# A change to a kernel

A Trainium2 kernel in raw Bass. Each change is traced through the code before it is run; then its result is given, and at the end why.

## The inputs

From the reference program:

~~~python
D_MODEL = 1024
BATCH = 1
SEQ = 256
DEPTH = 2
EPS = 1e-6
GLA_HEADS = 4
GLA_DK = 128
GLA_DV = 256
GLA_GATE_RANK = 16
GLA_GATE_TAU = 16.0
GLA_CHUNK = 64
GLA_PROJ = GLA_HEADS * (2 * GLA_DK + 2 * GLA_DV) + GLA_GATE_RANK
SWA_HEADS = 16
SWA_KV_HEADS = 4
SWA_GROUP = SWA_HEADS // SWA_KV_HEADS
SWA_HEAD_DIM = 64
SWA_WINDOW = 128
SWA_BLOCK = 128
ROT_DIM = SWA_HEAD_DIM // 4
ROPE_THETA = 500000.0
PEER_HEADS = 8
PEER_N_KEYS = 128
PEER_EXPERTS = PEER_N_KEYS * PEER_N_KEYS
PEER_TOPK = 16
PEER_QDIM = 256
PEER_BLOCK = 128
DEPTH_2 = 1
RET_HEADS = 4
RET_DK = 256
RET_DV = 256
RET_CHUNK = 128
MLA_HEADS = 8
MLA_NOPE = 128
MLA_ROPE = 64
MLA_V = 128
MLA_Q_LORA = 384
MLA_KV_LORA = 256
ATTN_BLOCK = 128
ROPE_THETA_2 = 10000.0
N_GROUPS = 4
EXPERTS_PER_GROUP = 8
TOP_K = 2
D_EXPERT = 256
RET_QK_W = RET_HEADS * RET_DK
RET_V_W = RET_HEADS * RET_DV
MLA_V_W = MLA_HEADS * MLA_V
IN_W = sum(SPLITS)
_drawn_inputs = setup_inputs
def setup_inputs(seed=0):
    out = dict(first_inputs(seed))
    for name, value in second_inputs(seed + 1).items():
        if name != "x":
            out[name + "_2"] = value
    return out
def setup_inputs(seed=0):
    import zlib
    import numpy as np
    out = dict(_drawn_inputs(seed))
    spreads = {}
    factors = {'norm_g': 3.077,
     'gla_b_g2': 3.75,
     'gla_norm_g': 5.56,
     'kv_mod_b': 4.792,
     'kv_norm_g': 8.0,
     'swa_sinks': 6.986,
     'norm1_2': 7.397,
     'norm2_2': 4.484,
     'q_norm_2': 8.0,
     'kv_norm_2': 8.0,
     'b_grp_2': 8.0,
     'b_exp_2': 6.089,
     'final_norm_2': 2.844}
    for name, (base, spread) in spreads.items():
        noise = np.random.default_rng([zlib.crc32(name.encode()), seed]).standard_normal(out[name].shape)
        drawn = base * np.exp(spread * noise) if base else spread * noise
        out[name] = __import__('jax').numpy.asarray(drawn.astype(out[name].dtype))
    for name, factor in factors.items():
        out[name] = (out[name] * factor).astype(out[name].dtype)
    return out
~~~

## The kernel

This version passes the check below. Parts that the changes do not touch are left out, as marked.

~~~python
from contextlib import ExitStack
import numpy as np
import concourse.bass as bass
from concourse import mybir
F32 = mybir.dt.float32
F32R = mybir.dt.float32r
I32 = mybir.dt.int32
U32 = mybir.dt.uint32
ALU = mybir.AluOpType
ACT = mybir.ActivationFunctionType
AX = mybir.AxisListType
P = 128
D = 1024
T = 256
DC = D // P
TT = T // P
# ... lines 17 to 20 left out
SH, SKV, SHD = 16, 4, 64
PH, NK, TOPK = 8, 128, 16
# ... lines 23 to 26 left out
NE = NG * EG
HG = 4
NEG = -1.0e30
# ... lines 30 to 40 stand in the diff
V_FIRST = 16
N_V = NK
V_ROWS = 3 * NK // 2
# ... lines 44 to 49 left out
MODS_DOWN = ((56, 88), (104, 136))
MODS_UP = (((40, 56), (88, 104)), ((136, 152),))
UP_ROWS = 16
UP_FROM = tuple(NK - 2 * UP_ROWS * len(segs) for segs in MODS_UP)
UP_DONE = tuple(UP_ROWS * sum(len(segs) for segs in MODS_UP[:l]) for l in range(3))
MODS_MOE = (152, 160)
BLOCKS = TT * 2
STEPS = NE + BLOCKS - 1
# ... lines 58 to 60 left out
SPLIT = [(name, k) for name, first, last in
# ... lines 62 to 75 left out
N_SLOTS = sum(n for _, n in STREAM)
# ... lines 77 to 85 left out
def offsets(table):
    at, out = 0, {}
# ... lines 88 to 109 left out
def shape_constants():
# ... lines 111 to 115 left out
    c["iota"] = np.tile(r, (P, 1))
# ... lines 117 to 154 left out
        for jb, lo in ((0, 0), (1, P)):
# ... lines 156 to 158 left out
    c["slots"] = np.tile(np.arange(BLOCKS * P), (P, 1))
# ... lines 160 to 163 left out
def block_program(nc, stream, vecs, xin, pos, wg2, subk, consts, consts_g, consts_s, consts2, consts_e, out):
    ctx = ExitStack()
    with ctx:
        def sb(name, shape, dt=F32):
            return ctx.enter_context(nc.sbuf_tensor(name, shape, dt))
        ring_all = sb("ring", [P, RING, CH])
        ring = [ring_all[:, i, :] for i in range(RING)]
        xT = sb("xT", [P, DC, T])
        hT = sb("hT", [P, DC, T])
        modv = sb("modv", [P, 160])
# ... lines 174 to 180 left out
        rs = sb("rs", [P, T])
        mean = sb("mean", [P, 4, T])
        route = mean[:, 0:3, :]
# ... lines 184 to 192 stand in the diff
        ARENA = NK * T
        N_LOADS = 5
        ROUTE_TILE = 56
        arena_at = nc.sbuf_base
        arena = sb("arena", [P, ARENA])
        def rounded(name, at, n):
            return nc.alloc_sbuf_tensor_at(name, [P, n], F32R, offset=arena_at + 4 * at)[:, :]
        bank = [ctx.enter_context(nc.psum_tensor(f"bank{i}", [P, 512], F32)) for i in range(8)]
        root = bank[6][:, T:2 * T]
        def V(name):
            return vec[:, VO[name][0]:VO[name][1]]
        def C(name):
            return cst[:, CO[name][0]:CO[name][1]]
        ident, ones, iota = C("ident"), C("ones"), C("iota")
        one_col = C("cols")[:, 4:5]
# ... lines 208 to 219 left out
        def sem(name):
            if name not in sems:
                sems[name] = ctx.enter_context(nc.semaphore(name))
            return sems[name]
        counts = {}
        def signal(name):
            counts[name] = counts.get(name, 0) + 1
            return sem(name)
        def signalled(name):
            return counts[name]
# ... lines 230 to 239 left out
        def head_rows(h, heads):
            per = heads // DC
# ... lines 242 to 245 left out
        ring_free = sem("ring_free")
        up_landed = [sem(f"up_landed{i}") for i in range(2)]
# ... lines 248 to 265 left out
        G, R, A, S, M, E, B, G2 = (Bag() for _ in range(8))
# ... lines 267 to 305 left out
        W = arena[:, 0:NK * T].rearrange("p (i t) -> p i t", i=NK)
# ... lines 307 to 315 left out
        S.k = ph(4 * T).rearrange("p (c t) -> p c t", c=4)
        S.v = ph(TT * 512).rearrange("p (a n) -> p a n", a=2)
        S.q = ph(8 * T).rearrange("p (c t) -> p c t", c=8)
        S.tmp = ph(T)
        S.cst = ph(NCS)
        S.h = ph(8 * T).rearrange("p (c t) -> p c t", c=8)
        S.mask, S.perm = S.cst[:, 0:384], S.cst[:, 384:384 + P]
# ... lines 323 to 365 left out
        E.upto, E.before = rope_c[:, 0:NE], rope_c[:, NE:2 * NE]
# ... lines 367 to 371 left out
        E.row = rope_s[:, 180:180 + STEPS]
        E.steps = rs[:, 0:5 * 36].bitcast(I32).rearrange("p (r s) -> p r s", r=5)
        UP_ROW, DOWN_ROW, BLOCK_NO, SLOT_AT, GATE_AT = range(5)
        E.slots = mean[:, 1:4, :].rearrange("p a t -> p (a t)")[:, CEO["slots"][0]:CEO["slots"][1]]
# ... lines 376 to 378 left out
        E.first = rounded("e_first", 18 * CH, CH).rearrange("p (a s) -> p a s", a=2)
        E.sort = rounded("e_sort", 19 * CH, CH).rearrange("p (a s) -> p a s", a=2)
        E.back = a_parts[:, :, :, :].rearrange("p x a t -> p (x a) t")
# ... lines 382 to 409 left out
        def v_used(sp, n, c, it=0):
# ... lines 411 to 426 left out
        def mod_parts(seg):
            if seg == MODS_GLA:
                return [arena[:, 2 * CH + i * P:2 * CH + (i + 1) * P] for i in range(24)]
            if seg == MODS_MOE:
                return [arena[:, ARENA - 3 * CH + i * P:ARENA - 3 * CH + (i + 1) * P] for i in range(8)]
            return [hT[:, 4 + i, 0:P] for i in range(4)]
        def first_buffer(i):
            return arena[:, 5 * CH + (i % 2) * CH:5 * CH + (i % 2 + 1) * CH]
        def first_part(i):
            return arena[:, 7 * CH + i * P:7 * CH + (i + 1) * P]
# ... lines 437 to 443 stand in the diff
            def slots(it, lo, hi):
                for k in range(lo, hi):
                    s = (at + k) % RING
                    sp.wait_ge(ring_free, it * RING + (at + k + 1))
                    sp.dma_start(ring[s][:, :], stream[it * RING + (main_row(at) + k)]).then_inc(landed[s], 16)
# ... lines 449 to 468 stand in the diff
                if RING <= i < RING + FIRST_MODS:
                    m = i - RING
                    if m in DIRECT_MODS:
                        sp.wait_ge(sem("first_direct"), DIRECT_MODS.index(m) + 1)
                    else:
                        sp.wait_ge(sem("first_product"), SUMMED_MODS.index(m) + 1)
# ... lines 475 to 477 left out
            def loads(first, last):
                whole = (last - first) // RING
                row = main_row(first)
                with sp.Fori(0, whole) as r:
                    for s in range(RING):
                        slot_ = (first + s) % RING
# ... lines 484 to 487 left out
            def mod_load(seg, m):
                j = mod_number(m)
                if m >= seg[0] + 2:
                    sp.wait_ge(sem("mod_made"), j - 1)
                sp.dma_start(mod_buffers(seg)[j % 2], stream[mod_row(m)]).then_inc(mod_landed[j % 2], 16)
            def loads_with_mods(first, last, seg, m, at):
                for i in range(first, last):
                    load(i)
                    for _ in range(at.count(i)):
                        mod_load(seg, m)
                        m += 1
                return m
# ... lines 500 to 514 stand in the diff
                for c in range(V_FIRST, V_FIRST + DRING):
                    if c % DRING < DRING - RING:
                        sp.wait_ge(sem(f"{n}_gated"), RING * (c % DRING + 1))
                    else:
                        v_used(sp, n, c - DRING)
                    v_load(c)
# ... lines 521 to 537 left out
            at = [8, 10, 14, gla + 1] + [gla + 2 + 3 * i // 2 for i in range(14)] + [gla + 27] * 6
# ... lines 539 to 570 left out
            row = step_row(UP_ROW, 1)
            for u in (2, 3):
                up_load(u, bass.ds(row, 4))
            row = step_row(UP_ROW, 2)
# ... lines 575 to 579 left out
            for p in range(3, STEPS):
                row = step_row(UP_ROW, p)
# ... lines 582 to 584 left out
                row = step_row(DOWN_ROW, p - 1)
# ... lines 586 to 589 left out
            row = step_row(DOWN_ROW, STEPS - 1)
# ... lines 591 to 817 left out
        def peer_pe(pe, l):
# ... lines 819 to 822 left out
            for a in range(TT):
                for h in range(PH):
# ... lines 825 to 829 left out
                    for half in range(2):
                        mm = pe.matmul(t[:, half * NK:(half + 1) * NK], R.q[:, 2 * h + half, a * P:(a + 1) * P],
                                       R.subk[:, half, :], start=True, stop=True)
# ... lines 833 to 835 left out
            up_pe(pe, l, 0, ROUTE_TILE)
            pe.wait_ge(sem(f"{n}_picked"), TT)
            for a in range(TT):
# ... lines 839 to 881 stand in the diff
                        w = w_parts[half % HALVES]
                        for q in range(4):
                            ws = slice(q * P, (q + 1) * P)
                            for i, (wp, hp) in enumerate(((0, 0), (0, 1), (1, 0))):
                                mm = pe.matmul(bank[k][:, 0:T], w[:, wp, ws], h_parts[:, hp, 4 * j + q, :],
                                               start=(j == 0 and q == 0 and i == 0),
                                               stop=(j == 1 and q == 3 and i == 2))
                                if j == 0 and q == 0 and i == 0:
                                    mm.then_inc(ring_free, 1)
                        mm.then_inc(sem(f"{n}_half_free"), 1)
                    if rows is not None and k % 2:
                        i = k // 2
                        pe.wait_ge(sem("up_made"), it * 2 + (UP_DONE[l] + UP_ROWS * rows + i + 1))
                        column(pe, bank[7][:, bass.ds(it * 2 + (UP_ROWS * rows + i), 1)], up_part(i)).then_inc(sem("up_column"), 1)
# ... lines 896 to 901 stand in the diff
                          start=False, stop=False, skip_group_check=True)
            with pe.Fori(0, NK // 16) as it:
                for k in range(16):
                    for e in range(2):
                        half = 2 * k + e
                        pe.wait_ge(sem(f"{n}_low"), it * 32 + (2 * NK + half + 1))
# ... lines 908 to 940 left out
        def attention_pe(pe, n, heads, vcols, vtok):
            def turned(h):
# ... lines 943 to 961 left out
        def swa_pe(pe):
# ... lines 963 to 981 left out
            def scores(h, t):
                c, rows = h // 2, slice((h % 2) * SHD, (h % 2 + 1) * SHD)
# ... lines 984 to 1345 left out
        def peer_act(act, l):
            n = f"p{l}"
            evict_split(act, evictions(act, f"peer{l}_q", f"{n}_q", lambda j: R.q[:, j, :], 16))
            base = MO[f"peer{l}_u"][0]
            def high(i_k, count, landing, table):
                slot_ = (table + i_k) % RING
                act.wait_ge(landed[slot_], landing)
                for j in range(2):
                    half = 2 * i_k + j
# ... lines 1355 to 1363 stand in the diff
                for h in range(PH):
                    copy_act(act, R.s[:, a, 2 * h:2 * h + 2, :], f"{n}_s{a}{h}",
                             lambda t: t[:, 0:2 * NK].rearrange("p (g n) -> p g n", g=2))
# ... lines 1367 to 1400 stand in the diff
                for j in range(2):
                    half = 2 * k + j
                    act.wait_ge(sem(f"{n}_parts_free"), it * 32 + (half + 1))
# ... lines 1404 to 1410 stand in the diff
                               ACT.Copy).then_inc(sem(f"{n}_ahigh"), 1)
            for k in range(16):
                down_high(k)
            with act.Fori(0, NK // 16 - 1) as it:
# ... lines 1415 to 1435 left out
        def attention_copies_act(act, n, heads, split):
            def out(h):
                act.wait_ge(full_sem(f"{n}_o{h}"), filled(f"{n}_o{h}"))
                rows, c = head_rows(h, heads)
# ... lines 1440 to 1463 left out
        def mix_act(act):
# ... lines 1465 to 1486 left out
            at = work.index(next(of for of in work if of[0] == ("gate_r", 0)))
            first, second = work[at][1], work[at + 1][1]
# ... lines 1489 to 1533 left out
            def high(u):
                act.wait_ge(sem(f"v_landed{u % RAWS}"), V_LANDED[0] + 16 * (u // RAWS + 1))
                if u >= PARTED:
                    act.wait_ge(sem("e_half"), u - PARTED + 1)
                for s in (slice(0, 2), slice(2, 4)):
                    act.activation(E.hl[u % PARTED][:, 0, s, :], E.raw[:, u % RAWS, s, :], ACT.Copy).then_inc(sem("e_high"), 1)
# ... lines 1540 to 1635 left out
            dve.tensor_tensor(t, r, r, ALU.mult).then_inc(signal("dve_step"), 1)
            dve.wait_ge(sem("dve_step"), signalled("dve_step"))
            dve.scalar_tensor_tensor(t, t, -0.5, m, ALU.mult, ALU.mult).then_inc(signal("dve_step"), 1)
            dve.wait_ge(sem("dve_step"), signalled("dve_step"))
            dve.scalar_tensor_tensor(r if out is None else out, t, 1.5, r, ALU.add, ALU.mult).then_inc(signal("dve_step"), 1)
            dve.wait_ge(sem("dve_step"), signalled("dve_step"))
# ... lines 1642 to 1654 left out
            dve.tensor_scalar(w, mean[:, 0, :], EPS, None, ALU.mult).then_inc(signal("dve_step"), 1)
            dve.wait_ge(sem("dve_step"), signalled("dve_step"))
# ... lines 1657 to 1664 left out
            dve.wait_ge(sem("dve_step"), signalled("dve_step"))
# ... lines 1666 to 1670 left out
                dve.tensor_copy(h_parts[:, 0, cs, :], src[:, cs, :]).then_inc(signal("dve_step"), 1)
                dve.wait_ge(sem("dve_step"), signalled("dve_step"))
# ... lines 1673 to 1677 left out
            dve.tensor_copy(h_parts[:, 0, 0:4, :], A.o[:, 0:4, :]).then_inc(signal("dve_step"), 1)
            dve.wait_ge(sem("dve_step"), signalled("dve_step"))
# ... lines 1680 to 1705 left out
                dve.tensor_scalar(tmp, r, lim, step, op, ALU.mult).then_inc(signal("dve_step"), 1)
                dve.wait_ge(sem("dve_step"), signalled("dve_step"))
                dve.tensor_tensor(r, r, tmp, ALU.add).then_inc(signal("dve_step"), 1)
                dve.wait_ge(sem("dve_step"), signalled("dve_step"))
            dve.tensor_scalar(r, r, PI_IN, -PI_IN, ALU.min, ALU.max).then_inc(signal("dve_step"), 1)
            dve.wait_ge(sem("dve_step"), signalled("dve_step"))
# ... lines 1712 to 1726 left out
                    dve.tensor_tensor(buf[:, 0:w], buf[:, 0:w], buf[:, w:2 * w], ALU.add).then_inc(signal("dve_step"), 1)
                    dve.wait_ge(sem("dve_step"), signalled("dve_step"))
# ... lines 1729 to 1732 left out
            dve.tensor_tensor(modv[:, 0:FIRST_MODS], t[:, 0:FIRST_MODS], V("mod_b")[:, 0:FIRST_MODS], ALU.add).then_inc(free_sem("mod"), 1)
# ... lines 1734 to 1738 left out
            dve.tensor_tensor(modv[:, at], tile_of(f"mods{g}")[:, 0:8], V("mod_b")[:, at], ALU.add).then_inc(free_sem(f"mods{g}"), 1)
# ... lines 1740 to 1744 left out
            dve.tensor_copy(ang, posi).then_inc(signal("dve_step"), 1)
            dve.wait_ge(sem("dve_step"), signalled("dve_step"))
            dve.tensor_scalar(ang, ang, inv, None, ALU.mult).then_inc(signal("dve_step"), 1)
            dve.wait_ge(sem("dve_step"), signalled("dve_step"))
            dve.tensor_scalar(k.bitcast(I32), ang, 1.0 / TWO_PI, None, ALU.mult).then_inc(signal("dve_step"), 1)
            dve.wait_ge(sem("dve_step"), signalled("dve_step"))
            dve.tensor_copy(kf, k.bitcast(I32)).then_inc(signal("dve_step"), 1)
            dve.wait_ge(sem("dve_step"), signalled("dve_step"))
            for c in (C1, C2, C3):
                dve.scalar_tensor_tensor(ang, kf, -c, ang, ALU.mult, ALU.add).then_inc(signal("dve_step"), 1)
                dve.wait_ge(sem("dve_step"), signalled("dve_step"))
            wrap(dve, ang, kf)
            dve.tensor_scalar(rope_s[:, :], ang, 1.0, None, ALU.mult).then_inc(signal("dve_step"), 1)
            dve.wait_ge(sem("dve_step"), signalled("dve_step"))
            dve.tensor_scalar(rope_c[:, :], ang, TWO_PI / 4, None, ALU.add).then_inc(signal("dve_step"), 1)
            dve.wait_ge(sem("dve_step"), signalled("dve_step"))
# ... lines 1761 to 1763 left out
            dve.tensor_scalar(rope_s[:, :], rope_s[:, :], sign, None, ALU.mult).then_inc(signal("dve_step"), 1)
            dve.wait_ge(sem("dve_step"), signalled("dve_step"))
        def gains_dve(dve, which):
            for i, g, at in which:
                dve.scalar_tensor_tensor(gain[:, i, :], modv[:, at:at + 8], 1.0, V(g), ALU.add, ALU.mult).then_inc(signal("dve_step"), 1)
            dve.wait_ge(sem("dve_step"), signalled("dve_step"))
        def exp_dve(dve, dst, x, tmp, tmp2):
            k = tmp.bitcast(I32)
            dve.tensor_scalar(k, x, 1.0 / LN2, None, ALU.mult).then_inc(signal("dve_step"), 1)
            dve.wait_ge(sem("dve_step"), signalled("dve_step"))
            dve.tensor_copy(tmp2, k).then_inc(signal("dve_step"), 1)
            dve.wait_ge(sem("dve_step"), signalled("dve_step"))
            dve.scalar_tensor_tensor(x, tmp2, -LN2_HI, x, ALU.mult, ALU.add).then_inc(signal("dve_step"), 1)
# ... lines 1777 to 1793 left out
        def gla_dve(dve):
# ... lines 1795 to 1838 left out
            for n in range(NCH - 1):
                for h in range(GH):
# ... lines 1841 to 1845 left out
                    else:
                        ins = dve.scalar_tensor_tensor(new, G.st[:, h, n % 2, :], G.dec[:, h, n:n + 1], t[:, 0:GDV],
# ... lines 1848 to 1852 left out
            for h in range(GH):
                dve.wait_ge(sem("g_sq"), h + 1)
                ins = dve.tensor_tensor(G.o[:, 2 * h:2 * h + 2, :], bank[4 + h][:, :].rearrange("p (e t) -> p e t", e=2),
# ... lines 1856 to 1874 left out
                    dve.tensor_tensor(G.o[:, 2 * h:2 * h + 2, :], G.o[:, 2 * h:2 * h + 2, :],
                                      r[:, h % 2:h % 2 + 1, :].broadcast_to([P, 2, T]), ALU.mult).then_inc(signal("g_y"), 1)
            for g in (3, 4):
# ... lines 1878 to 1910 stand in the diff
            values_p = bank[7][:, TOPK:TOPK + 256].rearrange("p (g k) -> p g k", g=16)
            parts_dve(dve, n, f"{l}b")
            for j in range(2, 16):
                split_lows(dve, f"peer{l}_q", j)
            dve.tensor_copy(iota16, iota[:, 0:TOPK]).then_inc(signal("dve_step"), 1)
            dve.wait_ge(sem("dve_step"), signalled("dve_step"))
            for a in range(TT):
# ... lines 1918 to 2008 left out
                dve.tensor_tensor(w3, w3,
                                            R.sum[:, 8:16].unsqueeze(2).broadcast_to([P, PH, TOPK]), ALU.mult).then_inc(signal(f"{n}_picked"), 1)
                dve.wait_ge(sem(f"{n}_picked"), signalled(f"{n}_picked"))
            for a in range(TT):
                dve.wait_ge(sem("turned"), TT * l + a + 1)
# ... lines 2014 to 2057 stand in the diff
                    dve.wait_ge(sem(f"{n}_high"), it * 32 + (2 * NK + half + 1))
                    w = d_parts[half % DHALVES]
                    dve.tensor_tensor(w[:, 1, :], v_slot(l, k)[:, j * 512:(j + 1) * 512],
                                      w[:, 0, :].bitcast(F32), ALU.subtract).then_inc(sem(f"{n}_low"), 1)
                dve.wait_ge(sem(f"{n}_ahigh"), it * 16 + (k + 1))
                dve.tensor_tensor(a_parts[:, k % 2, 1, :], W[:, bass.ds(it * 16 + k, 1), :].rearrange("p i t -> p (i t)"),
                                  a_parts[:, k % 2, 0, :].bitcast(F32), ALU.subtract).then_inc(sem(f"{n}_gated"), 1)
# ... lines 2065 to 2072 left out
            lo, hi = MODS_DOWN[l]
# ... lines 2074 to 2261 left out
        def moe_dve(dve):
# ... lines 2263 to 2301 left out
            def step(ins):
                ins.then_inc(signal("dve_step"), 1)
                dve.wait_ge(sem("dve_step"), signalled("dve_step"))
# ... lines 2305 to 2372 left out
            def low(u):
                for i, s in enumerate((slice(0, 2), slice(2, 4))):
                    dve.wait_ge(sem("e_high"), 2 * u + i + 1)
                    ins = dve.tensor_tensor(E.hl[u % PARTED][:, 1, s, :], E.raw[:, u % RAWS, s, :],
                                            E.hl[u % PARTED][:, 0, s, :].bitcast(F32), ALU.subtract)
                ins.then_inc(sem("e_low"), 1)
            def hidden(p):
                at = dve.value_load(E.steps[0:1, GATE_AT, p:p + 1], min_val=0, max_val=BLOCKS * NE - 1)
# ... lines 2381 to 2406 left out
            def y_low(c):
                cs = slice(c * P, (c + 1) * P)
                dve.wait_ge(sem("e_yhigh"), c + 1)
                dve.tensor_tensor(E.yp[1][:, :, cs], E.y[:, :, cs], E.yp[0][:, :, cs].bitcast(F32), ALU.subtract).then_inc(sem("e_ylow"), 1)
# ... lines 2411 to 2413 left out
            for c in range(DC):
                if c + 3 < DC:
                    y_low(c + 3)
# ... lines 2417 to 2442 stand in the diff
            c2_b = cact[:, 8:16].unsqueeze(2).broadcast_to([P, DC, P])
            for lo, hi, c in ((0, 2, c_b), (2, 8, c2_b if l else c_b)):
                with pool.Fori(0, hi - lo) as it:
                    for i in range(4):
                        j = j0 + 4 * lo + i
                        mod_pool(pool, seg, i, j, c, it)
        def moe_pool(pool):
            for a in range(TT):
                for h in range(2):
                    tile, ds = f"e_xt{a}{h}", slice(h * 512, (h + 1) * 512)
# ... lines 2453 to 2455 left out
            for u in range(2):
                for i, s in enumerate((slice(0, 2), slice(2, 4))):
                    pool.wait_ge(sem("e_high"), 2 * u + i + 1)
                    ins = pool.tensor_tensor(E.hl[u][:, 1, s, :], E.raw[:, u, s, :], E.hl[u][:, 0, s, :].bitcast(F32), ALU.subtract)
# ... lines 2460 to 2465 left out
            for p in range(1, STEPS):
                at = pool.value_load(E.steps[0:1, SLOT_AT, p:p + 1], min_val=0, max_val=(BLOCKS - 1) * P)
# ... lines 2468 to 2475 left out
        def mod_pool(pool, seg, i, j, c_b, it=None):
            buf, part = mod_buffers(seg)[j % 2], mod_parts(seg)[i % len(mod_parts(seg))]
            b3 = buf.rearrange("p (k n) -> p k n", k=DC)
            step = lambda k: 3 * j + k if it is None else it * 12 + (3 * j + k)
# ... lines 2480 to 2623 left out
~~~

## The check

Each version is built for the chip and then run in the instruction-level simulator with its race detector on. The run must end, and the outputs must be finite and agree with the reference within bounds. A version can fail by a data race, a semaphore race, a deadlock, NaN or inf, wrong values, a read of memory that it has not written, or a refusal by the build. The simulator fills memory that was never written with NaN and refuses most reads of bytes that still belong to an earlier tile.

## Change 1, to the kernel above

~~~diff
--- before.py
+++ after.py
@@ -30,11 +30,9 @@
 LOW = -3.0e38
 RING = 4
 HALVES = 4
-TURN = 16
-GROUPS = TURN // 4
-SCALED_G = (0, 2)
-PICKED_G = (1, 3)
-RELU_G = 3
+GROUP = 4
+GROUPS = T // GROUP
+TABLE_TILE = NK - GROUPS
 CH = 1024
 DHALVES = 8
 DRING = 8
@@ -184,9 +182,9 @@
         h_parts = sb("h_parts", [P, 2, DC, T], F32R)
         w_all = sb("w_parts", [P, HALVES, 2, CH // 2], F32R)
         w_parts = [w_all[:, i, :, :] for i in range(HALVES)]
-        hot1 = hT[:, :, :].rearrange("p s (k n) -> p (s k) n", k=2)
-        hot2 = h_parts[:, 0, :, :].rearrange("p s (k n) -> p (s k) n", k=2)
         a_parts = sb("a_parts", [P, 2, 2, T], F32R)
+        hot1 = hT[:, 4:8, :].rearrange("p s (k n) -> p (s k) n", k=2)
+        hot2 = a_parts[:, :, :, :].rearrange("p x a t -> p (x a t)").rearrange("p (s n) -> p s n", n=P)
         spare = h_parts[:, :, :, :].rearrange("p a c t -> p (a c t)")
         d_parts = [w_parts[i][:, :, :] for i in range(HALVES)]
         d_parts += [spare[:, i * CH:(i + 1) * CH].rearrange("p (a n) -> p a n", a=2) for i in range(DHALVES - HALVES)]
@@ -437,7 +435,7 @@
         def mod_number(m):
             return m - FIRST_MODS - sum(hi - lo for segs in MODS_UP for lo, hi in segs if m >= hi)
         def up_buffer(i):
-            return hT[:, 4 * i:4 * i + 4, :].rearrange("p c t -> p (c t)")
+            return hT[:, 2 * i:2 * i + 2, :].rearrange("p c t -> p (c t)")
         def up_part(i):
             return rs[:, i * P:(i + 1) * P]
         def up_loads(sp, l):
@@ -449,20 +447,21 @@
             for n, (lo, hi) in enumerate(MODS_UP[l]):
                 at = MO[f"peer{l}_u"][0] + UP_FROM[l] + 2 * UP_ROWS * n
                 row, done = mod_row(lo), UP_DONE[l] + UP_ROWS * n
-                for i in range(2):
-                    if n == 0:
-                        sp.wait_ge(ring_free, at - RING)
-                    if done:
-                        sp.wait_ge(sem("up_made"), done - 1 + i)
-                    sp.dma_start(up_buffer(i), stream[row + 3 * i]).then_inc(up_landed[i], 16)
                 if n == 0:
                     slots(-1, 0, RING)
+                for k in range(4):
+                    r, i = k // 2, k % 2
+                    slots(0, k, k + 1)
+                    if done + r:
+                        sp.wait_ge(sem("up_made" if i else "up_half"), done + r)
+                    sp.dma_start(up_buffer(i), stream[row + 3 * r, :, i * 512:(i + 1) * 512]).then_inc(up_landed[i], 16)
                 with sp.Fori(0, UP_ROWS // 2 - 1) as it:
-                    for i in range(2):
-                        slots(it, 2 * i, 2 * i + 2)
-                        sp.wait_ge(sem("up_made"), it * 2 + (done + i + 1))
-                        sp.dma_start(up_buffer(i), stream[it * 6 + (row + 3 * (i + 2))]).then_inc(up_landed[i], 16)
-                slots(UP_ROWS // 2 - 1, 0, RING)
+                    for k in range(4):
+                        r, i = k // 2, k % 2
+                        slots(it, RING + k, RING + k + 1)
+                        sp.wait_ge(sem("up_made" if i else "up_half"), it * 2 + (done + 2 + r))
+                        sp.dma_start(up_buffer(i), stream[it * 6 + (row + 3 * (2 + r)), :, i * 512:(i + 1) * 512])\
+                          .then_inc(up_landed[i], 16)
         @block.sync
         def _(sp):
             def load(i, row=None):
@@ -500,15 +499,15 @@
             def v_loads(l):
                 n, base, seg = f"p{l}", SO[f"peer{l}_v"][0], MODS_DOWN[l]
                 j0, row0 = mod_number(seg[0]), mod_row(seg[0])
-                def v_load(c):
+                def v_load(c, row=True):
                     sp.dma_start(v_slot(l, c), stream[base + 3 * (c // 2) + c % 2]).then_inc(v_landed(c), 16)
-                    if c % 4 == 3:
+                    if row and c % 4 == 3:
                         mod_load(seg, seg[0] + c // 4)
                 for c in range(RING):
                     sp.wait_ge(sem(f"{n}_low"), 2 * (NK - RING + c + 1))
-                    if c == RING - 1:
-                        sp.wait_ge(sem(f"{n}_table_free"), GROUPS + T // 4)
-                    v_load(c)
+                    v_load(c, False)
+                sp.wait_ge(sem(f"{n}_applied"), GROUPS + 2)
+                mod_load(seg, seg[0])
                 for c in range(RING, V_FIRST):
                     v_used(sp, n, c - RING)
                     v_load(c)
@@ -839,43 +838,35 @@
                 for k in range(3):
                     mm = pe.transpose(bank[4 + a][:, k * P:(k + 1) * P], R.pick[:, a, k, :], ident)
                 mm.then_inc(sem("turned"), 1)
-            if UP_FROM[l] > ROUTE_TILE:
-                up_pe(pe, l, ROUTE_TILE, UP_FROM[l])
+            up_pe(pe, l, ROUTE_TILE, TABLE_TILE)
             if l == 0:
                 pe.sem_inc(sem("up_column"), 2)
-            for i in range(len(MODS_UP[l])):
-                first = UP_FROM[l] + 2 * UP_ROWS * i
-                up_pe(pe, l, first, first + 2 * UP_ROWS, rows=i)
-            pe.sem_inc(sem(f"{n}_hot_free"), GROUPS)
-            pe.sem_inc(sem(f"{n}_table_free"), GROUPS)
-            pe.sem_inc(sem(f"{n}_parts_free"), HALVES)
-            with pe.Fori(0, T // TURN) as it:
-                for k in range(GROUPS):
-                    pe.wait_ge(sem(f"{n}_table_free"), it * GROUPS + (k + 1))
-                    if k == RELU_G:
-                        pe.wait_ge(sem(f"{n}_relu_hot2"), it + 1)
-                    else:
-                        pe.wait_ge(sem(f"{n}_hot2"), it * (GROUPS - 1) + (k + 1))
-                    if k in PICKED_G:
-                        pe.wait_ge(sem(f"{n}_picked_hot"), it * len(PICKED_G) + (PICKED_G.index(k) + 1))
-                    else:
-                        pe.wait_ge(sem(f"{n}_scaled_hot"), it * len(SCALED_G) + (SCALED_G.index(k) + 1))
-                    for s in range(4 * k, 4 * k + 4):
-                        mm = pe.matmul(bank[4 + k][:, (s % 4) * P:(s % 4 + 1) * P], hot2[:, s, :].bitcast(F32),
-                                       hot1[:, s, :], start=True, stop=True)
-                    mm.then_inc(sem(f"{n}_hot_free"), 1)
-            pe.wait_ge(sem(f"{n}_table_free"), GROUPS + T // 4)
-            pe.wait_ge(sem(f"{n}_hot_free"), GROUPS + T // 4)
-            pe.sem_inc(sem(f"{n}_parts_free"), DHALVES - HALVES)
-            pe.wait_ge(sem(f"{n}_gelu"), NK)
+            pe.sem_inc(sem(f"{n}_tabled"), 2)
+            for half in range(2):
+                first = TABLE_TILE + NK // 4 * half
+                up_pe(pe, l, first, first + NK // 4, rows=(first - UP_FROM[l]) // (2 * UP_ROWS) if first >= UP_FROM[l] else None,
+                      tables=GROUPS // 2 * half)
+            pe.sem_inc(sem(f"{n}_parts_free"), DHALVES)
+            pe.wait_ge(sem(f"{n}_applied"), GROUPS + 2)
             down_pe(pe, l)
             pe.wait_ge(sem("mods"), l + 1)
             act_y, dve_y = sem(f"{n}_ysb"), sem(f"{n}_ysb_dve")
             back_pe(pe, n, "kv" if l == 0 else "mid", {0: ((act_y, 1), (dve_y, 1)), 2: ((act_y, 2), (dve_y, 2))})
-        def up_pe(pe, l, first, last, rows=None):
+        def table_pe(pe, n, it, k, first):
+            pe.wait_ge(sem(f"{n}_hots"), it * 4 + (first + k + 1))
+            pe.wait_ge(sem(f"{n}_applied"), it * 4 + (first + k + 1))
+            for s in range(GROUP):
+                slot_ = GROUP * (k % 2) + s
+                mm = pe.matmul(bank[4 + k % 2][:, s * P:(s + 1) * P], hot2[:, slot_, :].bitcast(F32), hot1[:, slot_, :],
+                               start=True, stop=True)
+            mm.then_inc(sem(f"{n}_tabled"), 1)
+        def up_pe(pe, l, first, last, rows=None, tables=None):
             n = f"p{l}"
             with pe.Fori(0, (last - first) // 4) as it:
                 for k in range(4):
+                    if tables is not None:
+                        table_pe(pe, n, it, k, tables)
+                        pe.wait_ge(sem(f"{n}_gated_tile"), it * 4 + (tables + k + 1))
                     for j in range(2):
                         half = 2 * k + j
                         pe.wait_ge(sem(f"{n}_low"), it * 8 + (2 * first + half + 1))
@@ -896,6 +887,8 @@
         def down_pe(pe, l):
             n = f"p{l}"
             for b in range(4, 8):
+                if b == 7:
+                    pe.wait_ge(sem("up_rows"), l + 1)
                 pe.matmul(bank[b][:, 0:384], C("cols")[0:1, 5:6].broadcast_to([1, P]), cst[0:1, 0:384],
                           start=True, stop=False, skip_group_check=True)
                 pe.matmul(bank[b][:, 384:512], C("cols")[0:1, 5:6].broadcast_to([1, P]), cst[0:1, 0:P],
@@ -1355,9 +1348,9 @@
                     act.wait_ge(sem(f"{n}_half_free"), count + (j + 1))
                     act.activation(w_parts[half % HALVES][:, 0, :], ring[slot_][:, j * 512:(j + 1) * 512],
                                    ACT.Copy).then_inc(sem(f"{n}_high"), 1)
-            def gelu(i, k, count):
+            def gelu(i, k, count, out=None):
                 act.wait_ge(sem(f"{n}_half_free"), HALVES + count)
-                act.activation(W[:, i, :], bank[k][:, 0:T], ACT.Gelu).then_inc(sem(f"{n}_gelu"), 1)
+                act.activation(W[:, i, :] if out is None else out, bank[k][:, 0:T], ACT.Gelu).then_inc(sem(f"{n}_gelu"), 1)
             def tile_at(i):
                 return 16 * ((base + i) // RING + 1)
             for a in range(TT):
@@ -1367,34 +1360,26 @@
                     if a == TT - 1 and h in (2, 5):
                         high(h // 3, 2 * (h // 3), tile_at(h // 3), base)
             high(2, 4, tile_at(2), base)
-            for first, last in ((0, ROUTE_TILE), (ROUTE_TILE, NK - 8)):
-                if first:
-                    act.wait_ge(sem(f"{n}_picked"), TT)
-                with act.Fori(first // 8, last // 8) as it:
-                    for k in range(8):
-                        gelu(bass.ds(it * 8 + k, 1), k % 4, it * 16 + 2 * (k + 1))
-                        high((k + 3) % 8, it * 16 + 2 * (k + 3), it * 32 + tile_at(k + 3), base)
+            with act.Fori(0, ROUTE_TILE // 8) as it:
+                for k in range(8):
+                    gelu(bass.ds(it * 8 + k, 1), k % 4, it * 16 + 2 * (k + 1))
+                    high((k + 3) % 8, it * 16 + 2 * (k + 3), it * 32 + tile_at(k + 3), base)
+            act.wait_ge(sem(f"{n}_picked"), TT)
+            for i in range(ROUTE_TILE, TABLE_TILE):
+                gelu(slice(i, i + 1), i % 4, 2 * (i + 1))
+                high((i + 3) % 8, 2 * (i + 3), tile_at(i + 3), base)
+                if i == ROUTE_TILE:
+                    act.wait_ge(sem("turned"), TT * (l + 1))
+                at = TABLE_TILE + 4 * (i - ROUTE_TILE)
+                act.activation(W[:, at:at + 4, :], W[:, 0:4, :], ACT.Copy, scale=0.0, bias=1.0).then_inc(sem(f"{n}_ones"), 1)
+            with act.Fori(TABLE_TILE // 8, NK // 8 - 1) as it:
+                for k in range(8):
+                    gelu(None, k % 4, it * 16 + 2 * (k + 1), bank[k % 4][:, 0:T])
+                    high((k + 3) % 8, it * 16 + 2 * (k + 3), it * 32 + tile_at(k + 3), base)
             for i in range(NK - 8, NK):
-                gelu(slice(i, i + 1), i % 4, 2 * (i + 1))
+                gelu(None, i % 4, 2 * (i + 1), bank[i % 4][:, 0:T])
                 if i + 3 < NK:
                     high((i + 3) % 8, 2 * (i + 3), tile_at(i + 3), base)
-            act.wait_ge(sem("negated"), l + 1)
-            for it in range(T // TURN):
-                for i, k in enumerate(SCALED_G):
-                    act.wait_ge(sem(f"{n}_diff"), it * GROUPS + (k + 1))
-                    part = hot1[:, 4 * k:4 * k + 4, :]
-                    act.activation(part, part, ACT.Abs).then_inc(sem(f"{n}_abs"), 1)
-                    act.wait_ge(sem(f"{n}_abs"), it * len(SCALED_G) + (i + 1))
-                    for s in range(4 * k, 4 * k + 4):
-                        tok = slice(it * TURN + s, it * TURN + s + 1)
-                        ins = act.activation(hot1[:, s, :], hot1[:, s, :], ACT.Relu, scale=mean[:, 3, tok],
-                                             bias=route[:, 2, tok])
-                    ins.then_inc(sem(f"{n}_scaled_hot"), 1)
-                act.wait_ge(sem(f"{n}_diff2"), it + 1)
-                part = hot2[:, 4 * RELU_G:4 * RELU_G + 4, :]
-                act.activation(part, part.bitcast(F32), ACT.Abs).then_inc(sem(f"{n}_abs2"), 1)
-                act.wait_ge(sem(f"{n}_abs2"), it + 1)
-                act.activation(part, part.bitcast(F32), ACT.Relu, scale=-1.0, bias=one_col).then_inc(sem(f"{n}_relu_hot2"), 1)
             def down_high(k, it=0):
                 c = k
                 act.wait_ge(v_landed(c), it * 32 + v_landed_at(l, c))
@@ -1404,7 +1389,9 @@
                     act.activation(d_parts[half % DHALVES][:, 0, :], v_slot(l, c)[:, j * 512:(j + 1) * 512],
                                    ACT.Copy).then_inc(sem(f"{n}_high"), 1)
                 if k == 0:
-                    act.wait_ge(sem(f"{n}_table_free"), GROUPS + T // 4)
+                    act.wait_ge(sem(f"{n}_applied"), GROUPS + 2)
+                if k == 1:
+                    act.wait_ge(sem(f"{n}_gated_tile"), GROUPS + 4)
                 if k >= 2:
                     act.wait_ge(sem(f"{n}_parts_free"), it * 32 + (DHALVES + 2 * (k - 1)))
                 act.activation(a_parts[:, k % 2, 0, :], W[:, bass.ds(it * 16 + k, 1), :].rearrange("p i t -> p (i t)"),
@@ -1878,33 +1865,32 @@
                 mods_dve(dve, g)
             gains_dve(dve, ((1, "ng0b", 32),))
             update_dve(dve, "g_out", mod(16))
-        def up_mods_dve(dve, l):
-            sums = [bank[6][:, i * P:(i + 1) * P] for i in range(2)]
+        def up_row_dve(dve, l, row, done, j, it=0):
             c = cact[:, 8 * l:8 * l + 8]
-            steps = 2 * (DC - 1)
-            for n in range(len(MODS_UP[l])):
-                done = UP_DONE[l] + UP_ROWS * n
-                with dve.Fori(0, UP_ROWS // 2) as it:
-                    for k in range(DC):
-                        for i in range(2):
-                            w = up_buffer(i)[:, k * P:(k + 1) * P]
-                            if k == 0:
-                                dve.wait_ge(up_landed[i], it * 16 + (done * 8 + 16))
-                                dve.tensor_scalar(sums[i], w, c[:, 0:1], None, ALU.mult).then_inc(sem("up_step"), 1)
-                                continue
-                            dve.wait_ge(sem("up_step"), it * steps + (done // 2 * steps + 2 * k - 1 + i))
-                            if k < DC - 1:
-                                dve.scalar_tensor_tensor(sums[i], w, c[:, k:k + 1], sums[i], ALU.mult, ALU.add)\
-                                   .then_inc(sem("up_step"), 1)
-                            else:
-                                dve.wait_ge(sem("up_column"), it * 2 + (done + i + 1))
-                                dve.scalar_tensor_tensor(up_part(i), w, c[:, k:k + 1], sums[i], ALU.mult, ALU.add)\
-                                   .then_inc(sem("up_made"), 1)
+            r = row % 2
+            total = bank[6][:, r * P:(r + 1) * P]
+            at = lambda n, per: it * (2 * per) + ((done + row) * per + n)
+            w = up_buffer(j // 4)[:, j % 4 * P:(j % 4 + 1) * P]
+            if j % 4 == 0:
+                dve.wait_ge(up_landed[j // 4], at(16, 16))
+            if j == 0:
+                dve.tensor_scalar(total, w, c[:, 0:1], None, ALU.mult).then_inc(sem("up_step"), 1)
+                return
+            if j == 4:
+                dve.wait_ge(sem("up_half"), at(1, 1))
+            else:
+                dve.wait_ge(sem("up_step"), at(j if j < 4 else j - 1, 6))
+            if j == 7:
+                dve.wait_ge(sem("up_column"), at(1, 1))
+            out = up_part(r) if j == 7 else total
+            dve.scalar_tensor_tensor(out, w, c[:, j:j + 1], total, ALU.mult, ALU.add)\
+               .then_inc(sem({3: "up_half", 7: "up_made"}.get(j, "up_step")), 1)
+        def up_rows_dve(dve, l):
             dve.wait_ge(sem("up_column"), UP_DONE[l + 1] + 2)
             for n, (lo, hi) in enumerate(MODS_UP[l]):
-                dve.tensor_tensor(modv[:, lo:hi], bank[7][:, UP_ROWS * n:UP_ROWS * (n + 1)], V("mod_b")[:, lo:hi], ALU.add)\
-                   .then_inc(signal("dve_step"), 1)
-            dve.wait_ge(sem("dve_step"), signalled("dve_step"))
+                ins = dve.tensor_tensor(modv[:, lo:hi], bank[7][:, UP_ROWS * n:UP_ROWS * (n + 1)], V("mod_b")[:, lo:hi], ALU.add)
+            ins.then_inc(sem("up_rows"), 1)
+            dve.wait_ge(sem("up_rows"), l + 1)
         def peer_dve(dve, l):
             n = f"p{l}"
             iota16 = bank[7][:, 0:TOPK]
@@ -2014,44 +2000,53 @@
                 dve.tensor_copy(route[:, :, a * P:(a + 1) * P],
                                 bank[4 + a][:, 0:384].rearrange("p (k t) -> p k t", k=3)).then_inc(sem(f"{n}_route"), 1)
             dve.wait_ge(sem(f"{n}_route"), TT)
-            dve.tensor_scalar(mean[:, 3, :], route[:, 2, :], -1.0, None, ALU.mult).then_inc(sem("negated"), 1)
-            up_mods_dve(dve, l)
-            dve.wait_ge(sem(f"{n}_gelu"), NK)
-            def apply_tables(it, k):
-                dve.wait_ge(sem(f"{n}_hot_free"), it * GROUPS + (GROUPS + k + 1))
-                part = W[:, :, bass.ds(it * TURN + 4 * k, 4)]
-                dve.tensor_tensor(part, part, bank[4 + k][:, :].rearrange("p (t i) -> p i t", t=4),
-                                  ALU.mult).then_inc(sem(f"{n}_table_free"), 1)
-            iota_p, gates_p = bank[0][:, 0:P], bank[0][:, P:P + T]
-            dve.tensor_copy(iota_p, iota)
-            dve.tensor_copy(gates_p, route[:, 2, :]).then_inc(signal("dve_step"), 1)
-            dve.wait_ge(sem("dve_step"), signalled("dve_step"))
-            def ones2(it, k):
-                dve.wait_ge(sem(f"{n}_hot_free"), it * GROUPS + (k + 1))
-                dve.tensor_tensor(hot2[:, 4 * k:4 * k + 4, :], iota_p.unsqueeze(1).broadcast_to([P, 4, P]),
-                                  route[:, 1, bass.ds(it * TURN + 4 * k, 4)].unsqueeze(2).broadcast_to([P, 4, P]),
-                                  ALU.is_equal).then_inc(sem(f"{n}_hot2"), 1)
-            def picked(it, k):
-                dve.wait_ge(sem(f"{n}_diff"), it * GROUPS + (k + 1))
-                part = hot1[:, 4 * k:4 * k + 4, :]
-                dve.scalar_tensor_tensor(part, part, 0.0, gates_p[:, bass.ds(it * TURN + 4 * k, 4)].unsqueeze(2)
-                                         .broadcast_to([P, 4, P]), ALU.is_equal, ALU.mult).then_inc(sem(f"{n}_picked_hot"), 1)
-            for k in range(GROUPS):
-                if k != RELU_G:
-                    ones2(0, k)
-            picked(0, 1)
-            with dve.Fori(0, T // TURN - 1) as it:
-                for k in range(GROUPS):
-                    apply_tables(it, k)
-                    if k != RELU_G:
-                        ones2(it + 1, k)
-                    if k == 0:
-                        picked(it, 3)
-                picked(it + 1, 1)
-            for k in range(GROUPS):
-                apply_tables(T // TURN - 1, k)
-                if k == 0:
-                    picked(T // TURN - 1, 3)
+            iota_p = bank[6][:, T:T + P]
+            dve.tensor_copy(iota_p, iota).then_inc(signal("dve_step"), 1)
+            dve.memset(W[:, TABLE_TILE + NK // 4:NK, :], 1.0).then_inc(signal("dve_step"), 1)
+            dve.wait_ge(sem("dve_step"), signalled("dve_step"))
+            dve.sem_inc(sem(f"{n}_applied"), 2)
+            dve.sem_inc(sem(f"{n}_gated_tile"), 4)
+            def row_step(first, it, k, j):
+                if first >= UP_FROM[l] - TABLE_TILE:
+                    i = (first + TABLE_TILE - UP_FROM[l]) // (2 * UP_ROWS)
+                    up_row_dve(dve, l, k // 2, UP_DONE[l] + UP_ROWS * i, 4 * (k % 2) + j, it)
+            def make_hots(first, it, k):
+                dve.wait_ge(sem(f"{n}_tabled"), it * 4 + (first + k + 1))
+                at = it * 16 + GROUP * (first + k)
+                for s in range(GROUP):
+                    ins = dve.tensor_scalar(hot1[:, GROUP * (k % 2) + s, :], iota_p, route[:, 0, bass.ds(at + s, 1)],
+                                            route[:, 2, bass.ds(at + s, 1)], ALU.is_equal, ALU.mult)
+                    row_step(first, it, k, s)
+                dve.tensor_tensor(hot2[:, GROUP * (k % 2):GROUP * (k % 2 + 1), :], iota_p.unsqueeze(1).broadcast_to([P, GROUP, P]),
+                                  route[:, 1, bass.ds(at, GROUP)].unsqueeze(2).broadcast_to([P, GROUP, P]), ALU.is_equal)                   .then_inc(sem(f"{n}_hots"), 1)
+            def apply_table(first, it, k):
+                dve.wait_ge(sem(f"{n}_tabled"), it * 4 + (first + k + 3))
+                part = W[:, :, bass.ds(it * 16 + GROUP * (first + k), GROUP)]
+                dve.tensor_tensor(part, part, bank[4 + k % 2][:, :].rearrange("p (t i) -> p i t", t=GROUP), ALU.mult)\
+                   .then_inc(sem(f"{n}_applied"), 1)
+            def gate_tile(first, it, k):
+                dve.wait_ge(sem(f"{n}_gelu"), it * 4 + (TABLE_TILE + first + k + 1))
+                part = W[:, bass.ds(it * 4 + (TABLE_TILE + first + k), 1), :].rearrange("p i t -> p (i t)")
+                dve.tensor_tensor(part, part, bank[k % 4][:, 0:T], ALU.mult).then_inc(sem(f"{n}_gated_tile"), 1)
+            for k in range(4):
+                make_hots(0, 0, k)
+                if k == 1:
+                    dve.wait_ge(sem(f"{n}_ones"), TABLE_TILE - ROUTE_TILE)
+                if k >= 1:
+                    apply_table(0, 0, k - 1)
+                if k >= 2:
+                    gate_tile(0, 0, k - 2)
+            for first, turns in ((4, GROUPS // 8 - 1), (GROUPS // 2, GROUPS // 8)):
+                back = 1 if first == 4 else 0
+                with dve.Fori(back, turns + back) as it:
+                    for k in range(4):
+                        make_hots(first - 4 * back, it, k)
+                        apply_table(first - 4 * back, it, k - 1)
+                        gate_tile(first - 4 * back, it, k - 2)
+            apply_table(GROUPS, 0, -1)
+            gate_tile(GROUPS, 0, -2)
+            gate_tile(GROUPS, 0, -1)
+            up_rows_dve(dve, l)
             def down_low(k, it=0):
                 for j in range(2):
                     half = 2 * k + j
@@ -2417,26 +2412,17 @@
                 update_dve(dve, "e_y", mod(112 + 40), (c,))
         def peer_pool(pool, l):
             n, base = f"p{l}", MO[f"peer{l}_u"][0]
+            def lows(it, k):
+                for j in range(2):
+                    half = 2 * k + j
+                    pool.wait_ge(sem(f"{n}_high"), it * 8 + (half + 1))
+                    w = w_parts[half % HALVES]
+                    pool.tensor_tensor(w[:, 1, :], ring[(base + k) % RING][:, j * 512:(j + 1) * 512],
+                                       w[:, 0, :].bitcast(F32), ALU.subtract).then_inc(sem(f"{n}_low"), 1)
             with pool.Fori(0, NK // 4) as it:
                 for k in range(4):
-                    for j in range(2):
-                        half = 2 * k + j
-                        pool.wait_ge(sem(f"{n}_high"), it * 8 + (half + 1))
-                        w = w_parts[half % HALVES]
-                        pool.tensor_tensor(w[:, 1, :], ring[(base + k) % RING][:, j * 512:(j + 1) * 512],
-                                           w[:, 0, :].bitcast(F32), ALU.subtract).then_inc(sem(f"{n}_low"), 1)
-            pool.wait_ge(sem(f"{n}_route"), TT)
-            with pool.Fori(0, T // TURN) as it:
-                for k in range(GROUPS):
-                    pool.wait_ge(sem(f"{n}_hot_free"), it * GROUPS + (k + 1))
-                    pool.tensor_tensor(hot1[:, 4 * k:4 * k + 4, :], iota.unsqueeze(1).broadcast_to([P, 4, P]),
-                                       route[:, 0, bass.ds(it * TURN + 4 * k, 4)].unsqueeze(2).broadcast_to([P, 4, P]),
-                                       ALU.subtract).then_inc(sem(f"{n}_diff"), 1)
-                pool.wait_ge(sem(f"{n}_gelu"), NK)
-                pool.tensor_tensor(hot2[:, 4 * RELU_G:4 * RELU_G + 4, :], iota.unsqueeze(1).broadcast_to([P, 4, P]),
-                                   route[:, 1, bass.ds(it * TURN + 4 * RELU_G, 4)].unsqueeze(2).broadcast_to([P, 4, P]),
-                                   ALU.subtract).then_inc(sem(f"{n}_diff2"), 1)
-            pool.wait_ge(sem(f"{n}_hot_free"), GROUPS + T // 4)
+                    lows(it, k)
+            pool.wait_ge(sem(f"{n}_applied"), GROUPS + 2)
             seg = MODS_DOWN[l]
             first, j0 = (0, 2)[l], mod_number(seg[0])
             c_b = cact[:, 0:8].unsqueeze(2).broadcast_to([P, DC, P])
~~~

### Trace

1. The hunks, in the diff's order.
 - Constants: TURN and the old groups go. GROUP=4, GROUPS=64, TABLE_TILE=64.
 - Buffers: `hot1` becomes hT[:, 4:8], 8 slots of 128. `hot2` becomes all of `a_parts`, 1024 values, 8 slots.
 - `up_buffer(i)`: hT[:, 2i:2i+2], 512 columns, half a row each.
 - `up_loads`: half rows, new semaphore `up_half`, slots spread out.
 - `v_loads`: first `mod_load` moved behind `applied` ≥ 66.
 - PE: tables (banks 4, 5) interleaved with up tiles 64..127; `tabled`, `hots`, `applied`, `gated_tile`; bank 7 waits for `up_rows`.
 - ACT: tiles 64..95 of W filled with ones; late gelus written back into banks 0..3.
 - `down_high`: new waits at k=0 and k=1.
 - DVE: `up_row_dve`, `up_rows_dve`, `make_hots`, `apply_table`, `gate_tile`.
 - Pool: the difference work goes; the lows remain.

2. Ring loads. `slots(-1,0,RING)` gives chunks -4..-1, `slots(0,k,k+1)` gives 0..3, and seven trips of `slots(it, RING + k, ...)` give 4..31. The old code gave -1, 0..6 and 7 as groups, so the set and the order are unchanged.

3. Half-row buffers. Row r's first half waits `up_half` ≥ done+r, which j=3 of row r-1 raises; its second half waits `up_made` likewise. Row 0 of layer 0 has no such wait, but `slots(0,...)` precedes it with a `ring_free` wait later than the old `at - RING`. For layer 1, done=32 equals the 32 rows of layer 0. `up_landed` expects 16 per row, and one DMA per half supplies it.

4. `up_step` arithmetic. j=0,1,2 and 4,5,6 raise it, six per row. j=1 waits 1, j=2 waits 2, j=3 waits 3, j=4 waits `up_half`, j=5 waits 4, j=6 waits 5, j=7 waits 6. The per-trip factor is 12 for two rows. Each running sum is therefore read only after its writer signalled. Every dependent pair of Vector instructions here has its own wait.

5. Table handshake. PE adds 2 to `tabled`, DVE adds 2 to `applied`. For group g, `make_hots` waits tabled ≥ g+1 (table g-2 done, slots reused); PE waits hots ≥ g+1 and applied ≥ g+1 (bank g%2 emptied of g-2). `apply_table` waits tabled ≥ g+3. First trip g=0: 1, 1, 1, 3. Middle g=31, reached as first=32, it=0, k=-1: 34 = 2+32, bank[4 + 1]. Last g=63: 66 = 2+64. The counts close, and both layers cover 64 groups.

6. Could the engines lock? SP issues chunk 3 only after `up_half` ≥ 1, which `make_hots(0)` gives; tiles 60..63 use chunks already loaded. DVE at k=1 waits `ones` ≥ 8. ACT's eighth follows `high(66)`, which needs tile 64 finished; tile 64 needs only hots(0). Chunk 66 is issued before SP's `up_half` wait. PE's column after tile 65 needs `up_made` 1, from `make_hots(1)`, which precedes the `ones` wait. Later, chunk 4it+6 waits on hots(4it+3), which needs only tiles up to about 4it+1. No cycle appears.

7. Banks 0..3. ACT rewrites bank k in place, DVE reads it in `gate_tile`, PE overwrites it after gated_tile ≥ g+1; with the initial 4 that means tile g-4 gated. Closed by `pe.wait_ge(sem(f"{n}_gated_tile"), ...)`. Negative k picks bank[(-2)%4]=2 for tile 126, which agrees. Whether the left-out part of `down_pe` touches banks 2 or 3 early cannot be seen.

8. Ones. ACT writes 64+4·(i-56), so 64..95; DVE memsets 96..127. ACT writes after `turned`, DVE after `route`. ACT reads W[0:4], which its gelus wrote 56 tiles earlier; the direct lines for the gelu-to-PE wait are left out, though bank reuse requires one.

9. Down phase. `pe.sem_inc(parts_free, DHALVES)` fires without waiting for matmuls to complete. Could ACT overwrite h_parts under the last up matmul? ACT's own gelu(127) waited for half_free of all 256 halves, so that suspicion closes. `a_parts[0]` waits applied 66 and `a_parts[1]` waits gated_tile 68 = 4+64. Bank 6 was last used by DVE before the final apply; bank 7 is guarded by `up_rows`.

10. Operands. `make_hots` uses one PSUM input with two fp32 pointer scalars; `apply_table` and `gate_tile` each take one PSUM input. All are legal.

11. Vector against itself on W. `apply_table(g-1)` writes `W[:, :, bass.ds(..., GROUP)]`: all 128 tiles, four tokens. The instruction issued next is `gate_tile(g-2)`, which reads and rewrites `W[:, 64+g-2, :]`, all 256 tokens. The ranges cross. In the prologue at k=2: apply(1) writes tokens 4..7 of every tile, tile 64 included, then gate(0) reads tile 64, tokens 0..255. Is there a wait in between?

12. The only wait inside `gate_tile` is `gelu` ≥ it*4+(TABLE_TILE+first+k+1), for gate(0) the value 65. ACT raises it after tile 64's matmuls. Those depend on hots(0) and applied ≥ 1, the latter met by the initial 2. Nothing in that chain follows apply(1)'s completion. `applied` is incremented by apply(1), but DVE never waits on it.

13. Does queue order serve? The Trainium skill's page "VectorE: DVE Perf Modes" states that the drain does not make a same-engine read-after-write safe, that a consecutive reader saw the writer's tail stale, and that a semaphore or an intervening operation removes it. Here the two are adjacent. The kernel's `dve_step` waits and step 4's waits treat the same relation as needing a semaphore. The old `apply_tables` calls touched disjoint tokens, so they needed none; the new crossing needs one.

14. The reverse pair, gate(g-2) then apply(g), has `make_hots(g+1)` between and a wait on tabled g+3, which PE reaches only after hots(g), issued after gate(g-3). That also leaves gate(g-2) unacknowledged, though instructions stand between. The closing lines repeat the adjacent form: `apply_table(GROUPS, 0, -1)` then `gate_tile(GROUPS, 0, -2)`.

15. Weighing. Counts, deadlock and bank checks close as far as printed. The unordered write and read of W occurs in every trip of both layers, first at prologue k=2, on every schedule. The multiplications commute, so values might come out right if the engine keeps order, but the race detector looks at the ordering. The forecast is a data race on W between `apply_table` and `gate_tile`; the remaining doubt is whether the detector orders adjacent Vector instructions by itself.

Verdict before the run: it fails with a data race (chance of passing: 22 in 100).

### Result

The version failed with a data race.

~~~text
RaceCondition: Single-core race (core 0)
READ(arena) without proper synchronization with prior op WRITE(arena) which is DVE instruction #572, but this READ is only synchronized with DVE instructions through #568.
Prior Instruction I-17353 : DVE TensorTensor wait:S[p0_tabled]>=4 out=[dt.float32@arena_set+4:[[32768, 128], [256, 128], [1, 4]]] in=[dt.float32@arena_set+4:[[32768, 128], [256, 128], [1, 4]], dt.float32@bank5_set:[[512, 128], [1, 128], [128, 4]]] op=AluOpType.mult  update:S[p0_applied]++1
Current Instruction I-17355 : DVE TensorTensor wait:S[p0_gelu]>=65 out=[dt.float32@arena_set+16384:[[32768, 128], [1, 256]]] in=[dt.float32@arena_set+16384:[[32768, 128], [1, 256]], dt.float32@bank0_set:[[512, 128], [1, 256]]] op=AluOpType.mult  update:S[p0_gated_tile]++1
  Fil
~~~

## Trying a fix

Step 11 found it: I-17353 is apply(1), writing tokens 4..7 of every tile; I-17355 is gate(0), reading tile 64 at offset 16384. Its `p0_gelu` wait does not cover #572. Gate needs applied ≥ a+3 first; step 14's reverse pair needs gated_tile likewise.

~~~diff
--- before.py
+++ after.py
@@ -2022,7 +2022,9 @@
             def apply_table(first, it, k):
                 dve.wait_ge(sem(f"{n}_tabled"), it * 4 + (first + k + 3))
+                dve.wait_ge(sem(f"{n}_gated_tile"), it * 4 + (first + k + 3))
                 part = W[:, :, bass.ds(it * 16 + GROUP * (first + k), GROUP)]
                 dve.tensor_tensor(part, part, bank[4 + k % 2][:, :].rearrange("p (t i) -> p i t", t=GROUP), ALU.mult)\
                    .then_inc(sem(f"{n}_applied"), 1)
+                dve.wait_ge(sem(f"{n}_applied"), it * 4 + (first + k + 3))
             def gate_tile(first, it, k):
                 dve.wait_ge(sem(f"{n}_gelu"), it * 4 + (TABLE_TILE + first + k + 1))
~~~

After apply(a), `applied` reaches 2 + (a+1) = a+3, so the following gate reads finished data. Before apply(a), gates through a-2 give 4 + (a-1) = a+3. The last apply waits for 66 on both semaphores, and both counts are reached. Both waits concern earlier Vector work, so they close no new cycle. What remains is a second fault in the long change, hidden by an early stop in layer 0. Chance of passing: 76 in 100.

The patched version passed the check.

The run confirms that the check accepts the two waits together; nothing was run on a chip. The patch cures the fault: each gating follows a finished table product, and the reverse. The reverse wait was not tested alone, and where row sums run it largely repeats order already there. The rest of the change stays, and no second fault stopped the run.

## Why change 1 failed

The deciding rule is that a same-engine read-after-write on DVE needs a wait or an explicit drain, and issue order on the DVE queue does not replace it. The failing run's message applies it, and the skill page quoted in step 13 agrees.

Before the change these lines were protected because table products began after all gelus and touched disjoint tokens, with no second in-place pass over the tiles.

Chip effect is unclear. The Trainium skill measured stale data in a writer's last ≈32 bf16 columns. In pairs of the reported kind each shared element is read about 260 element positions after its write (not run).

The trace in hindsight. Steps 11 to 13 decided it: crossing ranges, a gelu wait met without the table product, and no queue-order guarantee.

Step 14 is false in two details. Where row sums run (all of layer 0, and groups 32..63 of layer 1), the `up_step` waits inside `make_hots(g+1)` wait on DVE instructions issued after gate(g-2), so the reverse pair is acknowledged there. For g=63 there is no `make_hots(g+1)`: gate(61) and `apply_table(GROUPS, 0, -1)` are adjacent. Recounted and right: 34 for g=31, 66 for g=63, gelu 65 for gate(0), tiles 64..95 and 96..127 for the ones, 256 halves before the last gelu.

By the code the reverse gap was real only for groups 2 to 30 of layer 1, before row sums run there, and at the last apply of each layer. No run reported it; the patched version closes it with the `gated_tile` wait. The last doubt in step 15 is settled: the detector does object to adjacent DVE instructions that share data without a wait.

Step 8 is false in one detail: no gelu-to-PE wait is left out there. `up_pe` is printed whole and has no direct wait on `gelu`. Its wait on `low` orders the bank's reuse, because PE's tile i+4 needs the lows of high(i+4), which ACT issues after gelu(i). Steps 6 and 7 leaned partly on left-out lines. The patched version adds waits of DVE on its own work and leaves the SP, PE and bank handshakes alone; it ran to the end, so those locks do not occur in the simulator run.

To carry over. When a change interleaves two in-place passes over one tensor on the same DVE queue and their ranges cross, check every crossing pair, in both directions. Between the two instructions there must be an explicit drain or a wait that can be met only after the earlier one has completed. The semaphore may be its own, one raised by a later compute instruction on that queue, as `up_step` is here, or one raised by an engine that itself waited for it. A wait that can be met before the earlier instruction completes, as the `gelu` wait can here, does not count.
